# A change to a kernel

A Trainium2 kernel in raw Bass. Each change is traced through the code before it is run; then its result is given, and at the end why.

## The inputs

From the reference program:

~~~python
D_MODEL = 2048
BATCH = 1
SEQ = 256
DEPTH = 2
N_MIXERS = 4
WIDTH = D_MODEL
EPS = 1e-6
CONV_WIDTH = 31
HG_HEAD_DIM = 128
HG_HEADS = WIDTH // HG_HEAD_DIM
HG_CHUNK = 64
DA_HEAD_DIM = 128
DA_HEADS = WIDTH // (2 * DA_HEAD_DIM)
DA_V_DIM = 2 * DA_HEAD_DIM
ROPE_THETA = 500000.0
ROPE_DIM = DA_HEAD_DIM // 4
Q_BLOCK = 128
FN_GROUPS = 8
FN_GROUP_DIM = WIDTH // FN_GROUPS
N_CONV = len(range(0, DEPTH, N_MIXERS))
N_HGRN = len(range(1, DEPTH, N_MIXERS))
N_DIFF = len(range(2, DEPTH, N_MIXERS))
N_FNET = len(range(3, DEPTH, N_MIXERS))
DEPTH_2 = 1
NUM_MIXERS = 2
ATT_HEAD_DIM = 64
ATT_Q_HEADS = D_MODEL // ATT_HEAD_DIM
ATT_KV_HEADS = ATT_Q_HEADS // 8
ATT_GROUP = ATT_Q_HEADS // ATT_KV_HEADS
WINDOW = 128
ATT_BLOCK = WINDOW
ROPE_THETA_2 = 10000.0
QKV_WIDTH = (ATT_Q_HEADS + 2 * ATT_KV_HEADS) * ATT_HEAD_DIM
SSM_D_INNER = 2 * D_MODEL
SSM_HEAD_DIM = 64
SSM_HEADS = SSM_D_INNER // SSM_HEAD_DIM
SSM_GROUPS = 8
SSM_HEADS_PER_GROUP = SSM_HEADS // SSM_GROUPS
def setup_inputs(seed=0):
    out = dict(first_inputs(seed))
    for name, value in second_inputs(seed + 1).items():
        if name != "x":
            out[name + "_2"] = value
    return out
def setup_inputs(seed=0):
    import zlib
    import numpy as np
    out = dict(_drawn_inputs(seed))
    spreads = {}
    factors = {'conv_norm': 3.629,
     'conv_dw_b': 2.884,
     'conv_ln_g': 4.503,
     'conv_ln_b': 5.29,
     'hgrn_o_norm': 5.939,
     'mixer_norm_2': 8.0,
     'ffn_norm_2': 6.002,
     'attn_q_norm_2': 8.0,
     'attn_k_norm_2': 8.0,
     'attn_sinks_2': 41.104}
    for name, (base, spread) in spreads.items():
        noise = np.random.default_rng([zlib.crc32(name.encode()), seed]).standard_normal(out[name].shape)
        drawn = base * np.exp(spread * noise) if base else spread * noise
        out[name] = jnp.asarray(drawn.astype(out[name].dtype))
    for name, factor in factors.items():
        out[name] = (out[name] * factor).astype(out[name].dtype)
    return out
~~~

## The kernel

This version passes the check below. Parts that the changes do not touch are left out, as marked.

~~~python
from contextlib import ExitStack
import numpy as np
import concourse.bass as bass
from concourse import mybir
F32 = mybir.dt.float32
F32R = mybir.dt.float32r
I32 = mybir.dt.int32
ACT = mybir.ActivationFunctionType
ALU = mybir.AluOpType
AX = mybir.AxisListType
P = 128
D = 2048
S = 256
TB = S // P
KT = D // P
GC = 512
CK = 2
CPG = KT // CK
SLOTS = 4
EPS = 1e-6
TAPS = 31
PE_TAPS = 6
DVE_TAPS = TAPS - PE_TAPS
STEPS = DVE_TAPS + 1
ADD_STEP = 14
PAD = TAPS // 2
VP = S + 2 * PAD + 2
HPG = GC // P
HD = 64
QH = D // HD
KVH = QH // 8
D_FF = 5632
FKT = D_FF // P
FJ = D_FF // GC
FCH = FKT // CK
LEVELS = [64, 32, 16, 8, 4, 2, 1]
TWO_PI = 2 * np.pi
LN_MIN = 2.0 ** -64
(R_DWB, R_LNG, R_LNB, R_NORM0, R_NORM1, R_NORM2, R_NORM3, R_F0, R_F1, R_B0, R_B1) = range(TAPS, TAPS + 11)
ROWS = TAPS + 11
# ... lines 41 to 48 left out
        self.last = {k: i for i, (k, c) in enumerate(self.seq) if c == chunks - 1}
# ... lines 50 to 52 left out
    def pair(self, k):
        return (self.pair0 + k) % 2
    def base(self, j):
        return self.chunk0 + j * len(self.seq)
    def done(self, j, k):
        return self.base(j) + self.last[k] + 1
    def use(self, j, k):
        return self.uses0[self.pair(k)] + j * self.uses_per[self.pair(k)] + k // 2
    def end(self, k):
        return self.last[k] + 1
# ... lines 63 to 72 left out
def is_first(j):
    return isinstance(j, int) and j == 0
class Hooks(dict):
    def put(self, tick, step):
        self.setdefault(tick, []).append(step)
        return self
    def later(self, ticks):
        return Hooks({t - ticks: steps for t, steps in self.items() if t >= ticks})
    def with_(self, other):
        for t, steps in other.items():
            self.setdefault(t, []).extend(steps)
        return self
def build(nc, t, out):
    ph = phases()
    ctx = ExitStack()
    with ctx:
        def sb(stack, name, shape, dt=F32):
            return stack.enter_context(nc.sbuf_tensor(name, shape, dt))
        def sem(name):
            return ctx.enter_context(nc.semaphore(name))
# ... lines 93 to 96 left out
        h_hi = sb(ctx, "h_hi", [P, KT, S], F32R)
        h_lo = sb(ctx, "h_lo", [P, KT, S], F32R)
        fg = sb(ctx, "fg", [P, TB, GC])
        ident = sb(ctx, "ident", [P, P])
        feat = sb(ctx, "feat", [P, KT, ROWS])
# ... lines 102 to 122 left out
        y_lo = sb(conv_s, "y_lo", [P, KT, S], F32R)
        vpad = sb(conv_s, "vpad", [P, KT, VP])
        cy = sb(conv_s, "cy", [P, KT, S])
        szt = sb(conv_s, "szt", [P, KT, S])
        atok = sb(conv_s, "atok", [P, TB, GC])
        sg = sb(conv_s, "sg", [P, TB, GC])
        rows = cy[0:ROWS, 0:8, :].rearrange("p a b -> p (a b)")
        ln_std = sb(conv_s, "ln_std", [P, S])
        ln_rstd = sb(conv_s, "ln_rstd", [P, S])
        conv_s.close()
        hs = ExitStack()
        o_all = sb(hs, "o_all", [P, 4, TB, GC])
        qtok = sb(hs, "qtok", [P, TB, GC])
# ... lines 136 to 144 left out
        E = sb(hs, "E", [P, 2, 2, HPG, S])
        ST = sb(hs, "ST", [P, 2, HPG, 2, P])
# ... lines 147 to 160 left out
        PT = sb(yl2, "PT", [P, 2, 3 * P])
# ... lines 162 to 169 left out
        acc = ctx.enter_context(nc.psum_tensor("acc", [P, 2, TB, GC], F32))
        T = ctx.enter_context(nc.psum_tensor("T", [P, 4, 512], F32))
        T01 = T[:, 0:2, :]
        T23 = T[:, 2:4, :]
        raw_in = [sem(f"raw_in{s}") for s in range(SLOTS)]
        hi_ready, split_ready, chunk_used = sem("hi_ready"), sem("split_ready"), sem("chunk_used")
        pair_free = [sem("pair_free0"), sem("pair_free1")]
        small_in, table_in, x_in = sem("small_in"), sem("table_in"), [sem(f"x_in{k}") for k in range(4)]
        const_ready, feat_T, feat_ready = sem("const_ready"), sem("feat_T"), sem("feat_ready")
        lb_diff, lb_ready = sem("lb_diff"), sem("lb_ready")
        x_done = sem("x_done")
        n_sq, n_ms, n_std, n_rstd, n_T, n_hi, n_lo = (sem(f"norm_{s}") for s in ("sq", "ms", "std", "rstd", "T", "hi", "lo"))
        c_a, c_sg, c_v, c_T, c_pad, c_tap = (sem(f"conv_{s}") for s in ("a", "sg", "v", "T", "pad", "tap"))
        c_diag, c_sums = sem("conv_diag"), sem("conv_sums")
        c_z, c_zT, c_zc, c_mean, c_d, c_sq, c_var, c_std, c_n, c_act, c_g, c_hi, c_lo = (
# ... lines 185 to 195 left out
        def rounded(ap):
            return ap.bitcast(F32)
        def flat(ap):
            return ap.rearrange("p a b -> p (a b)")
        def group_columns(k):
            return slice(k * GC, (k + 1) * GC)
        def slots(base, i):
            return base + i, i % SLOTS, base * (16 // SLOTS) + 16 * (i // SLOTS + 1)
        block = ctx.enter_context(nc.Block())
        @block.sync
        def _(sp):
            for k in range(4):
                sp.dma_start(x[:, :, group_columns(k)], t["x"].rearrange("a (b p) d -> p (a b) d", p=P)[:, :, group_columns(k)]
                             ).then_inc(x_in[k], 16)
            def stream(name, j, source):
                base = ph[name].base(j)
                for i, (k, c) in enumerate(ph[name].seq):
                    n, slot, _ = slots(base, i)
                    W, col = source(k)
                    if not (isinstance(n, int) and n < SLOTS):
                        sp.wait_ge(split_ready, n - SLOTS + 1)
                    sp.dma_start(raw[:, slot, :, :], W[c * CK * P:(c + 1) * CK * P, bass.ds(col, GC)]
                                 .rearrange("(k p) n -> p k n", p=P)).then_inc(raw_in[slot], 16)
            W = t["conv_w_in"][0]
            ab = lambda j: stream("conv_ab", j, lambda k: (W, k * D + j * GC))
            ab(0)
            with sp.Fori(1, 4) as j:
                ab(j)
            stream("conv_z", 0, lambda k: (W, 2 * D + k * GC))
            stream("conv_out", 0, lambda k: (t["conv_w_out"][0], k * GC))
            with sp.Fori(0, 4) as j:
                stream("hgrn", j, lambda k: (t["hgrn_w_in"][0], k * D + j * GC))
            stream("hgrn_z", 0, lambda k: (t["hgrn_w_in"][0], 4 * D + k * GC))
            stream("hgrn_out", 0, lambda k: (t["hgrn_w_out"][0], k * GC))
            stream("kv_q", 0, lambda k: (t["attn_w_qkv_2"][0], (k - 1) * GC if k else D))
            stream("att_out", 0, lambda k: (t["attn_w_o_2"][0], k * GC))
            with sp.Fori(0, FJ) as j:
                stream("gate_up", j, lambda k: (t[("ffn_w_gate_2", "ffn_w_up_2")[k]][0], j * GC))
            stream("down", 0, lambda k: (t["ffn_w_down_2"][0], k * GC))
            for k in range(4):
                sp.wait_ge(out_ready, k + 1)
                sp.dma_start(out.rearrange("a (b p) d -> p (a b) d", p=P)[:, :, group_columns(k)],
                             x[:, :, group_columns(k)]).then_inc(out_done, 16)
            sp.wait_ge(out_done, 64)
        @block.gpsimd
        def _(pool):
            nc.gpsimd.memset(eps[:, :], EPS).then_inc(const_ready, 1)
            nc.gpsimd.memset(ones[:, :], 1.0 / D).then_inc(const_ready, 1)
            nc.gpsimd.memset(vpad[:, :, :], 0.0).then_inc(const_ready, 1)
        @block.tensor
        def _(pe):
            def transposes(dst, src, done):
                for q in range(4):
                    for tb in range(TB):
                        at = (q % 2) * S + tb * P
                        last = nc.tensor.transpose(dst[:, q // 2, at:at + P], src[:, tb, q * P:(q + 1) * P], ident[:, :])
                last.then_inc(done, 1)
            def stream(name, j, hi, lo, hooks=None, need=None):
                p = ph[name]
                base = p.base(j)
                for i, (k, c) in enumerate(p.seq):
                    n, slot, _ = slots(base, i)
                    if need is not None and k == 0:
                        need(c)
                    if c == 0 and not (isinstance(p.use(j, k), int) and p.use(j, k) == 0):
                        pe.wait_ge(pair_free[p.pair(k)], 2 * p.use(j, k))
                    pe.wait_ge(split_ready, n + 1)
                    for kk in range(CK):
                        for tb in range(TB):
                            kt = c * CK + kk
                            o, a = acc[:, p.pair(k), tb, :], slice(tb * P, (tb + 1) * P)
                            nc.tensor.matmul(o, hi[:, kt, a], w_hi[:, slot, kk, :], start=kt == 0, stop=False)
                            nc.tensor.matmul(o, hi[:, kt, a], w_lo[:, slot, kk, :], start=False, stop=False)
                            last = nc.tensor.matmul(o, lo[:, kt, a], w_hi[:, slot, kk, :], start=False,
                                                    stop=kt == p.chunks * CK - 1)
                    last.then_inc(chunk_used, 1)
                    for f in (hooks or {}).get(i, ()):
                        f()
            def x_turn(s, k, free=None):
                if s == 0:
                    pe.wait_ge(x_in[k], 16)
                else:
                    pe.wait_ge(x_done, 4 * (s - 1) + k + 1)
                if k and s:
                    pe.wait_ge(n_lo, 4 * s + k)
                elif k > 1:
                    pe.wait_ge(n_lo, k - 1)
                if free is not None:
                    pe.wait_ge(*free)
                transposes(T23 if s == 0 and k % 2 else T01, x[:, :, group_columns(k)], n_T)
            def x_turns(name, s, free):
                at = Hooks()
                for k in range(4):
                    at.put(ph[name].end(k) + (4 if ph[name].last[k] == ph[name].last.get(0, 0) + 2 else 2),
                           lambda k=k: x_turn(s, k, free if k == 0 else None))
                return at
            def normed(s):
                return lambda c: pe.wait_ge(n_lo, 4 * s + c // 2 + 1)
            pe.wait_ge(small_in, 16 * 11)
            for kt in range(KT):
                last = nc.tensor.transpose(T[:, 2 + kt // 8, (kt % 8) * ROWS:(kt % 8 + 1) * ROWS],
                                           rows[:, kt * P:(kt + 1) * P], ident[0:ROWS, 0:ROWS])
            last.then_inc(feat_T, 1)
            x_turn(0, 0)
            pe.wait_ge(feat_ready, 2)
            x_turn(0, 1)
            def v_turn(j):
                pe.wait_ge(c_v, j + 1)
                if not is_first(j):
                    pe.wait_ge(c_pad, 2 * j)
                transposes(T01, atok, c_T)
            def tap_sum(j, q):
                if q == 0:
                    pe.wait_ge(c_pad, 2 * (j + 1))
# ... lines 310 to 318 left out
            def tap_sums(j):
                at = Hooks()
                for q in range(4):
                    at.put(8 + 2 * q, lambda q=q: tap_sum(j, q))
                return at
            def ab(j):
                if is_first(j):
                    stream("conv_ab", j, h_hi, h_lo, Hooks().put(0, lambda: x_turn(0, 2)).put(1, lambda: x_turn(0, 3)), normed(0))
                else:
                    stream("conv_ab", j, h_hi, h_lo, tap_sums(j - 1).put(4, lambda: v_turn(j - 1)))
            ab(0)
            ab(1)
            with pe.Fori(2, 4) as j:
                ab(j)
            def z_turn(k):
                pe.wait_ge(c_z, k + 1)
                if k == 0:
                    pe.wait_ge(c_pad, 8)
                else:
                    pe.wait_ge(c_zc, 2 * k)
                transposes(T01, sg, c_zT)
            def mean(j):
                pe.wait_ge(c_tap, 4 * STEPS * (j + 1) if j == 3 else 4 * (3 * STEPS + ADD_STEP + 1))
                for kt in range(4 * j, 4 * j + 4):
                    last = nc.tensor.matmul(T[:, 2, 0:S], ones[:, :], cy[:, kt, :], start=kt == 0, stop=kt == KT - 1)
                if j == 3:
                    last.then_inc(c_mean, 1)
# ... lines 346 to 360 left out
            stream("conv_out", 0, y_hi, y_lo, x_turns("conv_out", 1, (c_zc, 8)), lambda c: pe.wait_ge(c_lo, c // 2 + 1))
            def turn(j, i, src):
                pe.wait_ge(g_raw, 4 * j + i + 1)
                if i == 2:
                    pe.wait_ge(g_act, 5 * j + 1)
                elif i == 0 and not is_first(j):
                    pe.wait_ge(g_o, 2 * j)
                transposes(T23 if i == 1 else T01, src, g_T)
# ... lines 369 to 390 left out
            def process(j):
                at = Hooks().put(0, lambda: turn(j, 0, qtok)).put(1, lambda: turn(j, 1, aftok)).put(3, lambda: turn(j, 2, abtok))
                for l in range(9):
                    at.put(10 + 2 * l, lambda l=l: level(j, l))
                return at.put(28, lambda: av(j))
            def qaai(j):
                if is_first(j):
                    stream("hgrn", j, h_hi, h_lo, x_turns("conv_out", 1, None).later(32), normed(1))
                else:
                    stream("hgrn", j, h_hi, h_lo, process(j - 1))
# ... lines 401 to 404 left out
            def gated_turn(k):
                pe.wait_ge(g_y, k + 1)
                if k:
                    pe.wait_ge(g_lo, 2 * k)
                transposes(T23, sz, g_yT)
# ... lines 410 to 415 left out
            def k_turn():
                pe.wait_ge(a_rp, 1)
                for h in range(KVH):
                    for tb in range(TB):
                        last = nc.tensor.transpose(T[:, h // 2, (h % 2) * S + tb * P:(h % 2) * S + tb * P + P],
                                                   kdup[:, tb, h, :, :].rearrange("p a b -> p (a b)"), ident[:, :])
                last.then_inc(a_T, 1)
            def q_turn(g):
                pe.wait_ge(a_rp, g + 2)
                pe.wait_ge(a_cp, 2)
                if g:
                    pe.wait_ge(a_ptc, 8 * g)
                transposes(T01, ar, a_T)
# ... lines 429 to 449 left out
            def mix_v(g, i):
                for h in (2 * i, 2 * i + 1):
# ... lines 452 to 455 left out
                    nc.tensor.matmul(o(1), PT[:, h % 2, P:2 * P], v(0), start=True, stop=False)
                    nc.tensor.matmul(o(1), PT[:, h % 2, 2 * P:3 * P], v(1), start=False, stop=True).then_inc(a_o, 1)
            def y_turn(g):
                pe.wait_ge(a_y, g + 1)
                transposes(T23, ay, a_yT)
# ... lines 461 to 474 left out
            def f_turn(j):
                pe.wait_ge(f_y, j + 1)
                if not is_first(j):
                    pe.wait_ge(f_l, 2 * j)
                transposes(T01, fg, f_T)
            def gu(j):
                if is_first(j):
                    stream("gate_up", j, h_hi, h_lo, x_turns("att_out", 3, None).later(32), normed(3))
                else:
                    stream("gate_up", j, h_hi, h_lo, Hooks().put(3, lambda: f_turn(j - 1)))
# ... lines 485 to 487 left out
                gu(j)
            stream("down", 0, f_hi, f_lo, Hooks().put(3, lambda: f_turn(FJ - 1)),
                   lambda c: pe.wait_ge(f_l, 2 * (c // 2 + 1)))
        @block.scalar
        def _(act):
            A = nc.scalar.activation
            for dst, src in ((ident[:, :], t["c_ident"]), (rows[R_NORM0:R_NORM0 + 1, :], t["conv_norm"]),
                             (rows[0:TAPS, :], t["conv_dw"][0]), (rows[R_DWB:R_DWB + 1, :], t["conv_dw_b"]),
                             (rows[R_LNG:R_LNG + 1, :], t["conv_ln_g"]), (rows[R_LNB:R_LNB + 1, :], t["conv_ln_b"]),
                             (rows[R_NORM1:R_NORM1 + 1, :], t["hgrn_norm"]),
                             (rows[R_NORM2:R_NORM2 + 1, :], t["mixer_norm_2"]), (rows[R_NORM3:R_NORM3 + 1, :], t["ffn_norm_2"]),
                             (rows[R_F0:R_F0 + 2, :], t["hgrn_lb_fwd"]), (rows[R_B0:R_B0 + 2, :], t["hgrn_lb_bwd"])):
                act.dma_start(dst, src).then_inc(small_in, 16)
            def tables():
                for dst, src in ((lmask[:, :, :], t["c_lmask"]), (wmask[:, :], t["c_wmask"]),
                                 (inv_freq[:, :], t["c_inv_freq"][0].partition_broadcast(P)),
                                 (onorm[:, :], t["hgrn_o_norm"][0].partition_broadcast(P)),
                                 (qkn[:, 0, :], t["attn_q_norm_2"][0].partition_broadcast(P)),
                                 (qkn[:, 1, :], t["attn_k_norm_2"][0].partition_broadcast(P)),
                                 (sinks[:, :], t["attn_sinks_2"][0].partition_broadcast(P)),
                                 (posi[:, :], t["positions_2"].rearrange("a (b p) -> p (a b)", p=P))):
                    act.dma_start(dst, src, allow_slow_non_contiguous=True).then_inc(table_in, 16)
            def stream(name, j, hooks=None):
                base = ph[name].base(j)
                for i in range(len(ph[name].seq)):
                    n, slot, loads = slots(base, i)
                    act.wait_ge(raw_in[slot], loads)
                    if not (isinstance(n, int) and n < SLOTS):
                        act.wait_ge(chunk_used, n - SLOTS + 1)
                    A(w_hi[:, slot, :, :], raw[:, slot, :, :], ACT.Copy).then_inc(hi_ready, 1)
                    for f in (hooks or {}).get(i, ()):
                        f()
            def evacuate(name, j, k, norm, dst, func=ACT.Copy, done=None):
                act.wait_ge(n_rstd, norm + 1)
                act.wait_ge(chunk_used, ph[name].done(j, k))
                for tb in range(TB):
                    A(dst[:, tb, :], acc[:, ph[name].pair(k), tb, :], func, scale=rs[:, norm, tb:tb + 1]).then_inc(pair_free[ph[name].pair(k)], 1)
                nc.scalar.drain().then_inc(done, 1)
            def x_hi(s, k):
                act.wait_ge(n_T, 4 * s + k + 1)
                bank = 2 * (k % 2) if s == 0 else 0
                for q in range(4):
                    kt = 4 * k + q
                    last = A(h_hi[:, kt, :], T[:, bank + q // 2, (q % 2) * S:(q % 2 + 1) * S], ACT.Copy,
                             scale=feat[:, kt, R_NORM0 + s:R_NORM0 + s + 1])
                last.then_inc(n_hi, 1)
            def x_squares(s, k):
                if s == 0:
                    act.wait_ge(x_in[k], 16)
                else:
                    act.wait_ge(x_done, 4 * (s - 1) + k + 1)
                nc.scalar.drain()
                for tb in range(TB):
                    last = A(fg[:, tb, :], x[:, tb, group_columns(k)], ACT.Square, accum_out=ssq[:, tb, k:k + 1])
                last.then_inc(n_sq, 1)
            def x_std(s):
                if s == 0:
                    act.wait_ge(const_ready, 3)
                act.wait_ge(n_ms, s + 1)
                A(rms[:, 1, :], rms[:, 0, :], ACT.Sqrt, scale=1.0 / D, bias=eps[:, 0:1]).then_inc(n_std, 1)
            def x_norm(name, s):
                at = Hooks()
                for k in range(4):
                    e = ph[name].end(k)
                    at.put(e + 3, lambda k=k: x_squares(s, k)).put(e + 4, lambda k=k: x_hi(s, k))
                return at.put(ph[name].end(3) + 5, lambda: x_std(s))
            act.wait_ge(feat_T, 1)
            for b in range(2):
                A(feat[:, 8 * b:8 * b + 8, :].rearrange("p a b -> p (a b)"), T[:, 2 + b, 0:8 * ROWS], ACT.Copy).then_inc(feat_ready, 1)
            act.wait_ge(feat_ready, 2)
            def bounds_out():
                act.wait_ge(lb_diff, 2)
                for d in range(2):
                    A(lbt[:, d, 1, :], lbt[:, d, 0, :], ACT.Sigmoid, scale=-1.0)
                    A(lbt[:, d, 0, :], lbt[:, d, 0, :], ACT.Sigmoid).then_inc(lb_ready, 1)
            def pad_copy(j):
                act.wait_ge(c_T, j + 1)
                for b in range(2):
                    A(vpad[:, bass.ds(4 * j + 2 * b, 2), PAD:PAD + S], T[:, b, :].rearrange("p (a b) -> p a b", a=2),
                      ACT.Copy).then_inc(c_pad, 1)
            def diagonals(j, q):
                if q >= 2 or not is_first(j):
                    act.wait_ge(c_sums, 4 * j + q - 1)
                for i in range(PE_TAPS):
                    last = A(diag[:, q % 2, i, :], ident[:, :], ACT.Copy,
                             scale=flat(feat[:, bass.ds(4 * j + q, 1), DVE_TAPS + i:DVE_TAPS + i + 1]))
                last.then_inc(c_diag, 1)
            def v_steps(j):
                at = Hooks().put(2, lambda: b_out(j)).put(6, lambda: pad_copy(j))
                for q, tick in enumerate((4, 7, 10, 12)):
                    at.put(tick, lambda q=q: diagonals(j, q))
                return at
            def a_out(j):
                if not is_first(j):
                    act.wait_ge(c_T, j)
                evacuate("conv_ab", j, 0, 0, atok, ACT.Copy, c_a)
            def b_out(j):
                evacuate("conv_ab", j, 1, 0, sg, ACT.Sigmoid, c_sg)
            def ab(j):
                at = Hooks()
                if is_first(j):
                    for k in range(4):
                        at.put(k, lambda k=k: x_hi(0, k)).put(4 + k // 2, lambda k=k: x_squares(0, k))
                    at.put(6, lambda: x_std(0)).put(7, tables).put(12, bounds_out)
                else:
                    at = v_steps(j - 1)
                stream("conv_ab", j, at.put(10, lambda: a_out(j)))
            ab(0)
            ab(1)
            with act.Fori(2, 4) as j:
                ab(j)
            def z_out(k):
                if k:
                    act.wait_ge(c_zT, k)
                evacuate("conv_z", 0, k, 0, sg, ACT.Silu, c_z)
            def z_copy(k):
                act.wait_ge(c_zT, k + 1)
                for b in range(2):
                    A(szt[:, 4 * k + 2 * b:4 * k + 2 * b + 2, :].rearrange("p a b -> p (a b)"), T[:, b, :],
                      ACT.Copy).then_inc(c_zc, 1)
            at = v_steps(3)
            for k in range(3):
                at.put(8 * k + 10, lambda k=k: z_out(k)).put(8 * k + 15, lambda k=k: z_copy(k))
            stream("conv_z", 0, at)
            def layer_norm():
                z_out(3)
                z_copy(3)
                for q in range(4):
                    act.wait_ge(c_d, q + 1)
                    if q >= 2:
                        act.wait_ge(c_var, q - 1)
                    A(flat((atok, sg)[q % 2]), flat(cy[:, 4 * q:4 * q + 4, :]), ACT.Square).then_inc(c_sq, 1)
                act.wait_ge(c_var, 4)
                A(ln_std[:, :], T[:, 3, 0:S], ACT.Sqrt, bias=eps[:, 0:1]).then_inc(c_std, 1)
# ... lines 622 to 624 left out
            def ln_act(q):
                act.wait_ge(c_n, q + 1)
                for kt in range(4 * q, 4 * q + 4):
                    last = A(cy[:, kt, :], cy[:, kt, :], ACT.Silu, scale=feat[:, kt, R_LNG:R_LNG + 1], bias=feat[:, kt, R_LNB:R_LNB + 1])
                last.then_inc(c_act, 1)
            def ln_hi(q):
                act.wait_ge(c_g, q + 1)
                A(y_hi[:, 4 * q:4 * q + 4, :], cy[:, 4 * q:4 * q + 4, :], ACT.Copy).then_inc(c_hi, 1)
            at = Hooks().put(3, layer_norm).put(4, lambda: ln_hi(1)).put(4, lambda: ln_act(2)).put(5, lambda: ln_hi(2))
            at.put(5, lambda: ln_act(3)).put(6, lambda: ln_hi(3))
            stream("conv_out", 0, at.with_(x_norm("conv_out", 1)))
            def raw_out(j, k, dst):
                if not is_first(j):
                    if k < 3:
                        act.wait_ge(g_T, 3 * (j - 1) + k + 1)
                    else:
                        act.wait_ge(g_av, j)
                evacuate("hgrn", j, k, 1, dst, ACT.Copy, g_raw)
            def q_copy(j):
                act.wait_ge(g_T, 3 * j + 1)
                if not is_first(j):
                    act.wait_ge(g_mm, 9 * j)
                A(flat(qT[:, :, :]), flat(T01), ACT.Copy).then_inc(g_act, 1)
# ... lines 648 to 655 left out
            def ln(j, d):
                act.wait_ge(g_aff, 2 * j + d + 1)
                s = Bc[:, :, :] if d == 0 else E[:, 1, 0, :, :]
                A(flat(s), flat(s), ACT.Ln).then_inc(g_act, 1)
            def exp(j, l):
                act.wait_ge(g_D, 8 * j + max(l, 1))
                e = E[:, l % 2, :, :, :].rearrange("p a b c -> p (a b c)")
                A(e, e, ACT.Exp).then_inc(g_E, 1)
            def take(j, l):
                act.wait_ge(g_mm, 9 * j + l + 1)
                if l == 0 and not is_first(j):
                    act.wait_ge(g_av, j)
                A(ST[:, l, :, :, :].rearrange("p a b c -> p (a b c)"), flat(T01), ACT.Copy).then_inc(g_S, 1)
            def o_out(j):
                act.wait_ge(g_av, j + 1)
                A(flat(E[:, 1, 0, :, :]), flat(T01), ACT.Copy).then_inc(g_o, 1)
                A(flat(E[:, 1, 1, :, :]), flat(T01), ACT.Square).then_inc(g_o, 1)
            def o_std(j):
                act.wait_ge(g_ss, j + 1)
                A(ssh[:, 1, :], ssh[:, 0, :], ACT.Sqrt, scale=1.0 / P, bias=eps[:, 0:1]).then_inc(g_std, 1)
# ... lines 676 to 683 left out
            def qaai(j):
                at = x_norm("conv_out", 1).later(32) if is_first(j) else Hooks().put(0, lambda: raw_out(j - 1, 3, vtok)).with_(process(j - 1))
                for k, dst in enumerate((qtok, aftok, abtok)):
                    at.put(8 * k + 10, lambda k=k, dst=dst: raw_out(j, k, dst))
                stream("hgrn", j, at)
# ... lines 689 to 692 left out
            def hz_out(k):
                if k:
                    act.wait_ge(g_yT, k)
                evacuate("hgrn_z", 0, k, 1, sz, ACT.Silu, g_z)
            def hz_hi(k):
                act.wait_ge(g_yT, k + 1)
                for b in range(2):
                    A(flat(y_hi[:, 4 * k + 2 * b:4 * k + 2 * b + 2, :]), T[:, 2 + b, :], ACT.Copy).then_inc(g_hi, 1)
# ... lines 701 to 704 left out
            def sines():
                act.wait_ge(a_ang, 1)
                A(cs[:, 0, :, :].rearrange("p a b -> p (a b)"), ang[:, 0, :, :].rearrange("p a b -> p (a b)"), ACT.Sin)
                A(cs[:, 1, :, :].rearrange("p a b -> p (a b)"), ang[:, 1, :, :].rearrange("p a b -> p (a b)"), ACT.Sin).then_inc(a_cs, 1)
# ... lines 709 to 716 left out
            def q_std(g):
                act.wait_ge(a_ss, g + 2)
                w = 2 * KVH if g < 0 else 16
                A(ast[:, 1, 0:w], ast[:, 0, 0:w], ACT.Sqrt, scale=1.0 / HD, bias=eps[:, 0:1]).then_inc(a_std, 1)
            def qk_copy(g):
                act.wait_ge(a_T, g + 2)
                dst = kT if g < 0 else aqT
                for b in range(2):
                    A(flat(dst[:, 2 * b:2 * b + 2, :]), T[:, b, :], ACT.Copy).then_inc(a_cp, 1)
# ... lines 726 to 734 left out
            def p_copy(g, i):
                for h in (2 * i, 2 * i + 1):
                    act.wait_ge(a_pt, 8 * g + h + 1)
                    if 8 * g + h >= 2:
                        act.wait_ge(a_o, 8 * g + h - 1)
                    A(PT[:, h % 2, :], T[:, h % 2, 0:3 * P], ACT.Copy).then_inc(a_ptc, 1)
            def y_out_hi(g):
                act.wait_ge(a_yT, g + 1)
                for b in range(2):
                    A(flat(y_hi[:, 4 * g + 2 * b:4 * g + 2 * b + 2, :]), T[:, 2 + b, :], ACT.Copy).then_inc(a_hi, 1)
# ... lines 745 to 763 left out
            def g_out(j):
                if not is_first(j):
                    act.wait_ge(f_T, j)
                evacuate("gate_up", j, 0, 3, fg, ACT.Silu, f_g)
            def f_hi_out(j):
                act.wait_ge(f_T, j + 1)
                for b in range(2):
                    A(f_hi[:, bass.ds(4 * j + 2 * b, 2), :], T[:, b, :].rearrange("p (a b) -> p a b", a=2),
                      ACT.Copy).then_inc(f_h, 1)
            def gu(j):
                at = x_norm("att_out", 3).later(32) if is_first(j) else Hooks().put(5, lambda: f_hi_out(j - 1))
                stream("gate_up", j, at.put(10, lambda: g_out(j)))
# ... lines 776 to 781 left out
        def _(dve):
            V = nc.vector
            TT = nc.vector.tensor_tensor
            STT = nc.vector.scalar_tensor_tensor
            def settle():
                return nc.vector.drain()
            def stream(name, j, hooks=None):
                base = ph[name].base(j)
                for i in range(len(ph[name].seq)):
                    n, slot, _ = slots(base, i)
                    dve.wait_ge(hi_ready, n + 1)
                    TT(w_lo[:, slot, :, :], raw[:, slot, :, :], rounded(w_hi[:, slot, :, :]), ALU.subtract).then_inc(split_ready, 1)
                    for f in (hooks or {}).get(i, ()):
                        f()
            def low(dst, src, hi, done):
                TT(dst, src, rounded(hi), ALU.subtract).then_inc(done, 1)
            def x_lo(s, k):
                dve.wait_ge(n_hi, 4 * s + k + 1)
                bank = 2 * (k % 2) if s == 0 else 0
                for q in range(4):
                    kt = 4 * k + q
                    last = STT(out=h_lo[:, kt, :], in0=T[:, bank + q // 2, (q % 2) * S:(q % 2 + 1) * S],
                               scalar=feat[:, kt, R_NORM0 + s:R_NORM0 + s + 1], in1=rounded(h_hi[:, kt, :]),
                               op0=ALU.mult, op1=ALU.subtract)
                last.then_inc(n_lo, 1)
            def residual(name, k):
                dve.wait_ge(chunk_used, ph[name].done(0, k))
                for tb in range(TB):
                    TT(x[:, tb, group_columns(k)], acc[:, ph[name].pair(k), tb, :], x[:, tb, group_columns(k)],
                       ALU.add).then_inc(pair_free[ph[name].pair(k)], 1)
                settle().then_inc(out_ready if name == "down" else x_done, 1)
            def x_sums(s):
                dve.wait_ge(n_sq, 4 * (s + 1))
                V.tensor_reduce(rms[:, 0, :], ssq[:, :, :], AX.X, ALU.add).then_inc(n_ms, 1)
            def x_rstd(s):
                dve.wait_ge(n_std, s + 1)
                V.reciprocal(rs[:, s, :], rms[:, 1, :]).then_inc(n_rstd, 1)
            def x_norm(name, s):
                at = Hooks()
                for k in range(4):
                    e = ph[name].end(k)
                    at.put(e + 2, lambda k=k: residual(name, k)).put(e + 5, lambda k=k: x_lo(s, k))
                return at.put(ph[name].end(3) + 4, lambda: x_sums(s)).put(ph[name].end(3) + 6, lambda: x_rstd(s))
            def v_out(j):
                dve.wait_ge(c_a, j + 1)
                dve.wait_ge(c_sg, j + 1)
                TT(atok[:, :, :], atok[:, :, :], sg[:, :, :], ALU.mult).then_inc(c_v, 1)
            def taps(j, part, parts):
                n = 4 * STEPS
                for i in range(part * n // parts, (part + 1) * n // parts):
                    step, q = i // 4, i % 4
                    kt = bass.ds(4 * j + q, 1)
                    y = flat(cy[:, kt, :])
                    if i == 0:
                        dve.wait_ge(c_pad, 2 * (j + 1))
                    elif step:
                        dve.wait_ge(c_tap, j * n + i - 3)
                    if step == ADD_STEP:
                        dve.wait_ge(c_sums, 4 * j + 2 * (q // 2) + 2)
                        TT(y, y, T[:, 2 + q // 2, (q % 2) * S:(q % 2 + 1) * S], ALU.add).then_inc(c_tap, 1)
                        continue
                    tap = step - (step > ADD_STEP)
                    v = flat(vpad[:, kt, tap:tap + S])
                    w = flat(feat[:, kt, tap:tap + 1])
                    if step == 0:
                        V.tensor_scalar(y, v, w, flat(feat[:, kt, R_DWB:R_DWB + 1]), ALU.mult, ALU.add).then_inc(c_tap, 1)
                    else:
                        STT(out=y, in0=v, scalar=w, in1=y, op0=ALU.mult, op1=ALU.add).then_inc(c_tap, 1)
            def bounds_in():
                for d, (r0, r1) in enumerate(((R_F0, R_F1), (R_B0, R_B1))):
                    TT(lbt[:, d, 0, :], feat[:, :, r1], feat[:, :, r0], ALU.subtract).then_inc(lb_diff, 1)
            def ab(j, oldest):
                at = Hooks()
                if is_first(j):
                    for k in range(4):
                        at.put(k, lambda k=k: x_lo(0, k))
                    at.put(5, lambda: x_sums(0)).put(6, lambda: x_rstd(0)).put(8, bounds_in)
                else:
                    at.put(3, lambda: v_out(j - 1))
                    for c in range(8):
                        if not oldest:
                            at.put(c, lambda c=c: taps(j - 2, 8 + c, 16))
                        at.put(8 + c, lambda c=c: taps(j - 1, c, 16))
                stream("conv_ab", j, at)
            dve.wait_ge(feat_ready, 2)
            ab(0, False)
            ab(1, True)
            with dve.Fori(2, 4) as j:
                ab(j, False)
            at = Hooks().put(3, lambda: v_out(3))
            for c in range(8):
# ... lines 873 to 876 left out
            def block_of(q):
                return cy[:, 4 * q:4 * q + 4, :]
# ... lines 879 to 892 left out
            def ln_gate(q):
                dve.wait_ge(c_zc, 8)
                dve.wait_ge(c_act, q + 1)
                TT(block_of(q), block_of(q), szt[:, 4 * q:4 * q + 4, :], ALU.mult).then_inc(c_g, 1)
            def ln_lo(q):
                dve.wait_ge(c_hi, q + 1)
                low(y_lo[:, 4 * q:4 * q + 4, :], block_of(q), y_hi[:, 4 * q:4 * q + 4, :], c_lo)
# ... lines 900 to 904 left out
            def affine(j, d):
# ... lines 906 to 914 left out
                s = s[:, :, :].rearrange("p a b -> p (a b)")
                V.tensor_scalar(s, s, LN_MIN, None, ALU.max).then_inc(g_aff, 1)
            def scans(j):
                dve.wait_ge(g_act, 5 * j + 5)
# ... lines 919 to 924 left out
            def halves(a, c):
                v = a.rearrange("p h (b two c) -> p (h b) two c", two=2, c=c)
                return v[:, :, 0, :], v[:, :, 1, :]
            def bounds(c):
                n = HPG * S // (2 * c)
                f = halves(Bc[:, :, :], c)[0][:, :, c - 1:c]
                b = halves(Xc[:, :, :], c)[1][:, :, 0:1]
                return f.to_broadcast([P, n, c]), b.to_broadcast([P, n, c])
            def width(l):
                return P if l == 0 else LEVELS[l - 2]
# ... lines 935 to 970 left out
            def o_norm(j):
                dve.wait_ge(g_o, 2 * (j + 1))
                V.tensor_reduce(ssh[:, 0, :], E[:, 1, 1, :, :].rearrange("p a (b c) -> p (a b) c", c=P), AX.X, ALU.add).then_inc(g_ss, 1)
# ... lines 974 to 992 left out
            def qaai(j):
                stream("hgrn", j, x_norm("conv_out", 1).later(32) if is_first(j) else process(j - 1))
# ... lines 995 to 998 left out
            def gate(k):
                dve.wait_ge(g_on, k + 1)
                dve.wait_ge(g_z, k + 1)
                TT(sz[:, :, :], sz[:, :, :], o_all[:, k, :, :], ALU.mult).then_inc(g_y, 1)
            def z_lo(k):
                for b in range(2):
                    dve.wait_ge(g_hi, 2 * k + b + 1)
                    kk = slice(4 * k + 2 * b, 4 * k + 2 * b + 2)
                    low(flat(hy_lo[:, kk, :]), T[:, 2 + b, :], flat(y_hi[:, kk, :]), g_lo)
# ... lines 1008 to 1050 left out
            def sums(g):
                dve.wait_ge(a_sq, g + 2)
                nh = KVH if g < 0 else 8
                V.tensor_reduce(ast[:, 0, 0:TB * nh].rearrange("p (a b) -> p a b", a=TB),
                                asq[:, :, 0:nh * HD].rearrange("p a (b c) -> p a b c", c=HD), AX.X, ALU.add).then_inc(a_ss, 1)
# ... lines 1056 to 1115 left out
            def y_low(g):
                for b in range(2):
                    dve.wait_ge(a_hi, 2 * g + b + 1)
                    kk = slice(4 * g + 2 * b, 4 * g + 2 * b + 2)
                    low(flat(hy_lo[:, kk, :]), T[:, 2 + b, :], flat(y_hi[:, kk, :]), a_lo)
# ... lines 1121 to 1138 left out
            def f_lo_out(j):
                for b in range(2):
                    dve.wait_ge(f_h, 2 * j + b + 1)
                    kk = bass.ds(4 * j + 2 * b, 2)
                    low(f_lo[:, kk, :], T[:, b, :].rearrange("p (a b) -> p a b", a=2), f_hi[:, kk, :], f_l)
            def gu(j):
                stream("gate_up", j, x_norm("att_out", 3).later(32) if is_first(j) else
                       Hooks().put(2, lambda: u_out(j - 1)).put(6, lambda: f_lo_out(j - 1)))
# ... lines 1147 to 1154 left out
            residual("down", 3)
def constants():
    i = np.arange(P)
    levels = np.stack([((i[:, None] // (2 * c)) == (i[None] // (2 * c))) & ((i[:, None] // c) != (i[None] // c))
                       for c in LEVELS], 1).astype(np.int32)
    q, k = i[:, None], i[None]
    allowed = np.concatenate([k <= q, k > q, k <= q], 1)
    wmask = np.where(allowed, 0.0, -1e30).astype(np.float32)
    inv = (np.float32(10000.0) ** (-np.arange(0, HD, 2, dtype=np.float32) / np.float32(HD))).astype(np.float32)
    return {"c_ident": np.eye(P, dtype=np.float32), "c_lmask": levels, "c_wmask": wmask, "c_inv_freq": inv[None]}
_INS = ["x", "conv_norm", "conv_w_in", "conv_dw", "conv_dw_b", "conv_ln_g", "conv_ln_b", "conv_w_out", "hgrn_norm",
        "hgrn_w_in", "hgrn_lb_fwd", "hgrn_lb_bwd", "hgrn_o_norm", "hgrn_w_out", "positions_2", "mixer_norm_2",
        "ffn_norm_2", "attn_w_qkv_2", "attn_q_norm_2", "attn_k_norm_2", "attn_sinks_2", "attn_w_o_2", "ffn_w_gate_2",
        "ffn_w_up_2", "ffn_w_down_2"]
def kernel(**inputs):
    import concourse.bacc as _bacc
    from concourse.bass_utils import run_bass_kernel_spmd as _run
    nc = _bacc.Bacc("TRN2", target_bir_lowering=False, num_devices=1)
    arrays, handles = {}, {}
    given = {name: np.ascontiguousarray(inputs[name]) for name in _INS} | constants()
    for name, a in given.items():
        arrays[f"in_{name}_dram"] = a
        handles[name] = nc.dram_tensor(f"in_{name}_dram", a.shape, mybir.dt.from_np(a.dtype), kind="ExternalInput").ap()
    out = nc.dram_tensor("out_0_dram", (1, S, D), F32, kind="ExternalOutput").ap()
    build(nc, handles, out)
    r = _run(nc, [arrays], core_ids=[0])
    return r.results[0]["out_0_dram"]
~~~

## The check

Each version is built for the chip and then run in the instruction-level simulator with its race detector on. The run must end, and the outputs must be finite and agree with the reference within bounds. A version can fail by a data race, a semaphore race, a deadlock, NaN or inf, wrong values, a read of memory that it has not written, or a refusal by the build. The simulator fills memory that was never written with NaN and refuses most reads of bytes that still belong to an earlier tile.

## Change 1, to the kernel above

~~~diff
--- before.py
+++ after.py
@@ -126,7 +126,7 @@
         szt = sb(conv_s, "szt", [P, KT, S])
         atok = sb(conv_s, "atok", [P, TB, GC])
         sg = sb(conv_s, "sg", [P, TB, GC])
-        rows = cy[0:ROWS, 0:8, :].rearrange("p a b -> p (a b)")
+        xT = szt
         ln_std = sb(conv_s, "ln_std", [P, S])
         ln_rstd = sb(conv_s, "ln_rstd", [P, S])
         conv_s.close()
@@ -175,7 +175,7 @@
         hi_ready, split_ready, chunk_used = sem("hi_ready"), sem("split_ready"), sem("chunk_used")
         pair_free = [sem("pair_free0"), sem("pair_free1")]
         small_in, table_in, x_in = sem("small_in"), sem("table_in"), [sem(f"x_in{k}") for k in range(4)]
-        const_ready, feat_T, feat_ready = sem("const_ready"), sem("feat_T"), sem("feat_ready")
+        const_ready, feat_in, xT_in = sem("const_ready"), sem("feat_in"), [sem(f"xT_in{k}") for k in range(4)]
         lb_diff, lb_ready = sem("lb_diff"), sem("lb_ready")
         x_done = sem("x_done")
         n_sq, n_ms, n_std, n_rstd, n_T, n_hi, n_lo = (sem(f"norm_{s}") for s in ("sq", "ms", "std", "rstd", "T", "hi", "lo"))
@@ -204,12 +204,16 @@
         block = ctx.enter_context(nc.Block())
         @block.sync
         def _(sp):
-            for k in range(4):
+            def turned_in(k):
+                sp.dma_start(xT[:, 4 * k:4 * k + 4, :], t["x_turned"][:, 4 * k:4 * k + 4, :]).then_inc(xT_in[k], 16)
+            def x_rows_in(k):
                 sp.dma_start(x[:, :, group_columns(k)], t["x"].rearrange("a (b p) d -> p (a b) d", p=P)[:, :, group_columns(k)]
                              ).then_inc(x_in[k], 16)
-            def stream(name, j, source):
+            def stream(name, j, source, hooks=None):
                 base = ph[name].base(j)
                 for i, (k, c) in enumerate(ph[name].seq):
+                    for f in (hooks or {}).get(i, ()):
+                        f()
                     n, slot, _ = slots(base, i)
                     W, col = source(k)
                     if not (isinstance(n, int) and n < SLOTS):
@@ -217,7 +221,12 @@
                     sp.dma_start(raw[:, slot, :, :], W[c * CK * P:(c + 1) * CK * P, bass.ds(col, GC)]
                                  .rearrange("(k p) n -> p k n", p=P)).then_inc(raw_in[slot], 16)
             W = t["conv_w_in"][0]
-            ab = lambda j: stream("conv_ab", j, lambda k: (W, k * D + j * GC))
+            def ab(j):
+                at = Hooks()
+                if is_first(j):
+                    for k in range(4):
+                        at.put(k, lambda k=k: turned_in(k)).put(4, lambda k=k: x_rows_in(k))
+                stream("conv_ab", j, lambda k: (W, k * D + j * GC), at)
             ab(0)
             with sp.Fori(1, 4) as j:
                 ab(j)
@@ -272,17 +281,12 @@
                     for f in (hooks or {}).get(i, ()):
                         f()
             def x_turn(s, k, free=None):
-                if s == 0:
-                    pe.wait_ge(x_in[k], 16)
-                else:
-                    pe.wait_ge(x_done, 4 * (s - 1) + k + 1)
-                if k and s:
+                pe.wait_ge(x_done, 4 * (s - 1) + k + 1)
+                if k:
                     pe.wait_ge(n_lo, 4 * s + k)
-                elif k > 1:
-                    pe.wait_ge(n_lo, k - 1)
                 if free is not None:
                     pe.wait_ge(*free)
-                transposes(T23 if s == 0 and k % 2 else T01, x[:, :, group_columns(k)], n_T)
+                transposes(T01, x[:, :, group_columns(k)], n_T)
             def x_turns(name, s, free):
                 at = Hooks()
                 for k in range(4):
@@ -291,15 +295,9 @@
                 return at
             def normed(s):
                 return lambda c: pe.wait_ge(n_lo, 4 * s + c // 2 + 1)
-            pe.wait_ge(small_in, 16 * 11)
-            for kt in range(KT):
-                last = nc.tensor.transpose(T[:, 2 + kt // 8, (kt % 8) * ROWS:(kt % 8 + 1) * ROWS],
-                                           rows[:, kt * P:(kt + 1) * P], ident[0:ROWS, 0:ROWS])
-            last.then_inc(feat_T, 1)
-            x_turn(0, 0)
-            pe.wait_ge(feat_ready, 2)
-            x_turn(0, 1)
             def v_turn(j):
+                if is_first(j):
+                    pe.wait_ge(small_in, 16)
                 pe.wait_ge(c_v, j + 1)
                 if not is_first(j):
                     pe.wait_ge(c_pad, 2 * j)
@@ -323,7 +321,7 @@
                 return at
             def ab(j):
                 if is_first(j):
-                    stream("conv_ab", j, h_hi, h_lo, Hooks().put(0, lambda: x_turn(0, 2)).put(1, lambda: x_turn(0, 3)), normed(0))
+                    stream("conv_ab", j, h_hi, h_lo, None, normed(0))
                 else:
                     stream("conv_ab", j, h_hi, h_lo, tap_sums(j - 1).put(4, lambda: v_turn(j - 1)))
             ab(0)
@@ -491,14 +489,10 @@
         @block.scalar
         def _(act):
             A = nc.scalar.activation
-            for dst, src in ((ident[:, :], t["c_ident"]), (rows[R_NORM0:R_NORM0 + 1, :], t["conv_norm"]),
-                             (rows[0:TAPS, :], t["conv_dw"][0]), (rows[R_DWB:R_DWB + 1, :], t["conv_dw_b"]),
-                             (rows[R_LNG:R_LNG + 1, :], t["conv_ln_g"]), (rows[R_LNB:R_LNB + 1, :], t["conv_ln_b"]),
-                             (rows[R_NORM1:R_NORM1 + 1, :], t["hgrn_norm"]),
-                             (rows[R_NORM2:R_NORM2 + 1, :], t["mixer_norm_2"]), (rows[R_NORM3:R_NORM3 + 1, :], t["ffn_norm_2"]),
-                             (rows[R_F0:R_F0 + 2, :], t["hgrn_lb_fwd"]), (rows[R_B0:R_B0 + 2, :], t["hgrn_lb_bwd"])):
-                act.dma_start(dst, src).then_inc(small_in, 16)
+            act.dma_start(feat[:, :, :], t["features"]).then_inc(feat_in, 16)
+            act.dma_start(ident[:, :], t["c_ident"]).then_inc(small_in, 16)
             def tables():
+                act.wait_ge(small_in, 16)
                 for dst, src in ((lmask[:, :, :], t["c_lmask"]), (wmask[:, :], t["c_wmask"]),
                                  (inv_freq[:, :], t["c_inv_freq"][0].partition_broadcast(P)),
                                  (onorm[:, :], t["hgrn_o_norm"][0].partition_broadcast(P)),
@@ -524,12 +518,14 @@
                     A(dst[:, tb, :], acc[:, ph[name].pair(k), tb, :], func, scale=rs[:, norm, tb:tb + 1]).then_inc(pair_free[ph[name].pair(k)], 1)
                 nc.scalar.drain().then_inc(done, 1)
             def x_hi(s, k):
-                act.wait_ge(n_T, 4 * s + k + 1)
-                bank = 2 * (k % 2) if s == 0 else 0
+                if s == 0:
+                    act.wait_ge(xT_in[k], 16)
+                else:
+                    act.wait_ge(n_T, 4 * (s - 1) + k + 1)
                 for q in range(4):
                     kt = 4 * k + q
-                    last = A(h_hi[:, kt, :], T[:, bank + q // 2, (q % 2) * S:(q % 2 + 1) * S], ACT.Copy,
-                             scale=feat[:, kt, R_NORM0 + s:R_NORM0 + s + 1])
+                    src = xT[:, kt, :] if s == 0 else T[:, q // 2, (q % 2) * S:(q % 2 + 1) * S]
+                    last = A(h_hi[:, kt, :], src, ACT.Copy, scale=feat[:, kt, R_NORM0 + s:R_NORM0 + s + 1])
                 last.then_inc(n_hi, 1)
             def x_squares(s, k):
                 if s == 0:
@@ -541,8 +537,6 @@
                     last = A(fg[:, tb, :], x[:, tb, group_columns(k)], ACT.Square, accum_out=ssq[:, tb, k:k + 1])
                 last.then_inc(n_sq, 1)
             def x_std(s):
-                if s == 0:
-                    act.wait_ge(const_ready, 3)
                 act.wait_ge(n_ms, s + 1)
                 A(rms[:, 1, :], rms[:, 0, :], ACT.Sqrt, scale=1.0 / D, bias=eps[:, 0:1]).then_inc(n_std, 1)
             def x_norm(name, s):
@@ -551,10 +545,7 @@
                     e = ph[name].end(k)
                     at.put(e + 3, lambda k=k: x_squares(s, k)).put(e + 4, lambda k=k: x_hi(s, k))
                 return at.put(ph[name].end(3) + 5, lambda: x_std(s))
-            act.wait_ge(feat_T, 1)
-            for b in range(2):
-                A(feat[:, 8 * b:8 * b + 8, :].rearrange("p a b -> p (a b)"), T[:, 2 + b, 0:8 * ROWS], ACT.Copy).then_inc(feat_ready, 1)
-            act.wait_ge(feat_ready, 2)
+            act.wait_ge(feat_in, 16)
             def bounds_out():
                 act.wait_ge(lb_diff, 2)
                 for d in range(2):
@@ -587,8 +578,9 @@
                 at = Hooks()
                 if is_first(j):
                     for k in range(4):
-                        at.put(k, lambda k=k: x_hi(0, k)).put(4 + k // 2, lambda k=k: x_squares(0, k))
-                    at.put(6, lambda: x_std(0)).put(7, tables).put(12, bounds_out)
+                        at.put(k, lambda k=k: x_hi(0, k)).put(6 + k // 2, lambda k=k: x_squares(0, k))
+                    at.put(8, lambda: x_std(0)).put(9, tables).put(12, bounds_out)
+                    act.wait_ge(const_ready, 3)
                 else:
                     at = v_steps(j - 1)
                 stream("conv_ab", j, at.put(10, lambda: a_out(j)))
@@ -797,10 +789,10 @@
                 TT(dst, src, rounded(hi), ALU.subtract).then_inc(done, 1)
             def x_lo(s, k):
                 dve.wait_ge(n_hi, 4 * s + k + 1)
-                bank = 2 * (k % 2) if s == 0 else 0
                 for q in range(4):
                     kt = 4 * k + q
-                    last = STT(out=h_lo[:, kt, :], in0=T[:, bank + q // 2, (q % 2) * S:(q % 2 + 1) * S],
+                    src = xT[:, kt, :] if s == 0 else T[:, q // 2, (q % 2) * S:(q % 2 + 1) * S]
+                    last = STT(out=h_lo[:, kt, :], in0=src,
                                scalar=feat[:, kt, R_NORM0 + s:R_NORM0 + s + 1], in1=rounded(h_hi[:, kt, :]),
                                op0=ALU.mult, op1=ALU.subtract)
                 last.then_inc(n_lo, 1)
@@ -855,7 +847,7 @@
                 if is_first(j):
                     for k in range(4):
                         at.put(k, lambda k=k: x_lo(0, k))
-                    at.put(5, lambda: x_sums(0)).put(6, lambda: x_rstd(0)).put(8, bounds_in)
+                    at.put(7, lambda: x_sums(0)).put(8, lambda: x_rstd(0)).put(9, bounds_in)
                 else:
                     at.put(3, lambda: v_out(j - 1))
                     for c in range(8):
@@ -863,7 +855,7 @@
                             at.put(c, lambda c=c: taps(j - 2, 8 + c, 16))
                         at.put(8 + c, lambda c=c: taps(j - 1, c, 16))
                 stream("conv_ab", j, at)
-            dve.wait_ge(feat_ready, 2)
+            dve.wait_ge(feat_in, 16)
             ab(0, False)
             ab(1, True)
             with dve.Fori(2, 4) as j:
@@ -1162,16 +1154,22 @@
     wmask = np.where(allowed, 0.0, -1e30).astype(np.float32)
     inv = (np.float32(10000.0) ** (-np.arange(0, HD, 2, dtype=np.float32) / np.float32(HD))).astype(np.float32)
     return {"c_ident": np.eye(P, dtype=np.float32), "c_lmask": levels, "c_wmask": wmask, "c_inv_freq": inv[None]}
-_INS = ["x", "conv_norm", "conv_w_in", "conv_dw", "conv_dw_b", "conv_ln_g", "conv_ln_b", "conv_w_out", "hgrn_norm",
-        "hgrn_w_in", "hgrn_lb_fwd", "hgrn_lb_bwd", "hgrn_o_norm", "hgrn_w_out", "positions_2", "mixer_norm_2",
-        "ffn_norm_2", "attn_w_qkv_2", "attn_q_norm_2", "attn_k_norm_2", "attn_sinks_2", "attn_w_o_2", "ffn_w_gate_2",
+_INS = ["x", "conv_w_in", "conv_w_out", "hgrn_w_in", "hgrn_o_norm", "hgrn_w_out", "positions_2",
+        "attn_w_qkv_2", "attn_q_norm_2", "attn_k_norm_2", "attn_sinks_2", "attn_w_o_2", "ffn_w_gate_2",
         "ffn_w_up_2", "ffn_w_down_2"]
+_ROWS = ["conv_dw", "conv_dw_b", "conv_ln_g", "conv_ln_b", "conv_norm", "hgrn_norm", "mixer_norm_2", "ffn_norm_2",
+         "hgrn_lb_fwd", "hgrn_lb_bwd"]
+def turned(a):
+    return np.ascontiguousarray(a.reshape(a.shape[0], KT, P).transpose(2, 1, 0))
+def laid_out(inputs):
+    rows = np.concatenate([np.asarray(inputs[name]).reshape(-1, D) for name in _ROWS])
+    return {"features": turned(rows), "x_turned": turned(np.asarray(inputs["x"])[0])}
 def kernel(**inputs):
     import concourse.bacc as _bacc
     from concourse.bass_utils import run_bass_kernel_spmd as _run
     nc = _bacc.Bacc("TRN2", target_bir_lowering=False, num_devices=1)
     arrays, handles = {}, {}
-    given = {name: np.ascontiguousarray(inputs[name]) for name in _INS} | constants()
+    given = {name: np.ascontiguousarray(inputs[name]) for name in _INS} | laid_out(inputs) | constants()
     for name, a in given.items():
         arrays[f"in_{name}_dram"] = a
         handles[name] = nc.dram_tensor(f"in_{name}_dram", a.shape, mybir.dt.from_np(a.dtype), kind="ExternalInput").ap()
~~~

### Trace

1. The diff, in order.
- `rows` (over `cy`) goes; `xT = szt` names the `[P, KT, S]` tile.
- Semaphores `feat_T` and `feat_ready` go; `feat_in` and four `xT_in` come.
- SP: `turned_in(k)` and `x_rows_in(k)` become hooks at ticks 0..3 and 4 of the first `conv_ab`.
- PE: `x_turn` loses s == 0; the feature transposes and the first turns go; `v_turn` gains `small_in >= 16` for j = 0; `ab(0)` has no hooks.
- ACT: one load of `feat`, one of `ident`; `tables` waits on `small_in`; `x_hi` reads `xT` for s = 0 and counts `n_T` from s - 1; `const_ready` moves before the stream; squares go to 6 and 7, std to 8, tables to 9.
- DVE: `x_lo` reads `xT` for s = 0; sums 7, rstd 8, bounds 9; it waits on `feat_in`.
- Host: `_ROWS`, `turned`, `laid_out`, and a shorter `_INS`.

2. Does the host layout match the row indices? `_ROWS` gives conv_dw at 0..30, dw_b 31, ln_g 32, ln_b 33, conv_norm 34, hgrn_norm 35, mixer_norm_2 36, ffn_norm_2 37, lb_fwd 38 and 39, lb_bwd 40 and 41. `range(TAPS, TAPS + 11)` assigns R_DWB 31, R_LNG 32, R_LNB 33, R_NORM0..3 34..37, R_F0 and R_F1 38 and 39, R_B0 and R_B1 40 and 41. The old loads show one row for each norm, two for each bound and 31 for `conv_dw[0]`, so 42 rows, equal to ROWS. The sequence agrees item by item.

3. Is the turn itself right? `a.reshape(R, KT, P).transpose(2, 1, 0)` puts `a[r, kt*128 + p]` at `[p, kt, r]`. The old transposes of `rows[:, kt*P:(kt+1)*P]` made `feat[p, kt, r]`, the same. For x, `[p, kt, s] = x[s, kt*128 + p]`. The old path put column block q of group k at kt = 4k + q with token tb*128 + p. It matches. `x_turned` is `[128, 16, 256]`, and its slice `4k:4k+4` fits `xT`.

4. Who writes `szt` around the early reads? Printed writes are `turned_in` and `z_copy(k)`, the latter at `8 * k + 15` of `conv_z` for k = 0..2 and in `layer_norm` for k = 3. Does `z_copy(0)` race with `x_lo(0, 0..3)` on DVE? PE waits `n_lo >= c // 2 + 1` in `ab(0)`, reaching 4 at c = 6, then increments `chunk_used`; ACT waits on `chunk_used` for every later chunk. So DVE's reads precede ACT's overwrite through PE. ACT's own reads lie far earlier on its strict FIFO and have been consumed by DVE through `n_hi`. Lines 102 to 122 are left out, so an overlap of the outer tiles cannot be read; `szt` is its own allocation within `conv_s`, whose overlay `hs` is used after conv. The new bytes are ordered on both sides.

5. Who orders the DMA into `xT` before its reads? ACT: `act.wait_ge(xT_in[k], 16)`, one DMA per semaphore, so 16 is complete; the Trainium skill's page on DMA says that only the full count means all data landed. DVE: `n_hi >= k + 1` follows ACT's wait. `feat` is waited on by both ACT and DVE with `feat_in >= 16`. PE takes no printed operand from `feat`.

6. Run the first `conv_ab` for a cycle. SP: turned 0, load 0, turned 1, load 1, up to load 3, then four x loads, then `split_ready >= 1` for load 4. The x loads wait for nothing. ACT: `const_ready >= 3` from Pool, which waits for nothing; copy 0; `x_hi(0,0)`. DVE: split 0, then `x_lo(0,0)` on `n_hi >= 1`. PE chunk 0: `n_lo >= 1`, `split_ready >= 1`, `chunk_used` 1. ACT copy 4 needs `chunk_used >= 1`; copy 6 needs 3, thus PE chunk 2 with `n_lo >= 2`, given at DVE tick 1. Copy 10 needs 7, thus chunk 6 with `n_lo >= 4`, given at tick 3. Nothing circles here.

7. Do the moved norm steps meet each other? ACT tick 6: squares 0 and 1; tick 7: squares 2 and 3, so `n_sq` = 4. DVE tick 7: split 7 needs `hi_ready >= 8`, which ACT's copy 7 gives before its hooks, then `x_sums` on `n_sq >= 4`. ACT copy 8 needs `chunk_used >= 5`, thus split 4, long past; then `x_std` on `n_ms >= 1`. DVE tick 8: `hi_ready >= 9` comes from copy 8, before `x_std`; then `x_rstd` on `n_std >= 1`. ACT tick 10: `a_out` needs `n_rstd >= 1` and `done(0, 0)`. `phases` is partly left out, but `a_out` stays at tick 10 as before. Its rstd comes from DVE tick 8, which needs nothing from ACT beyond tick 8. `bounds_in` at DVE tick 9 needs only `hi_ready >= 10`; ACT waits at 12. These meet in the required direction.

8. Does anything read `x` without `x_in`? ACT's squares wait on `x_in[k]` for all four groups. DVE's `residual` comes after its `n_sq >= 4`; PE's `x_turn(1, k)` follows `x_done`. Removing PE's own `x_in` waits leaves each later reader ordered through these.

9. Counts of `n_T`: four fewer increments. For s = 1, k = 0, PE makes it 1 and `x_hi` waits for 4*0 + 0 + 1 = 1; for s = 3, k = 3, the wait is 12 and the twelfth turn gives 12. `n_hi` and `n_lo` still start with four for s = 0, so `4 * s + k + 1` stands, as do PE's `4 * s + k` and `normed`. The PSUM index of later turns starts at bank 0 both before and after.

10. `ident` readers. PE's first printed use is now `v_turn(0)` at tick 4 of `ab(1)`, after `small_in >= 16`; the later loop's calls start with j = 1. `tap_sums(0)` starts at tick 8. ACT's `diagonals(0, q)` come after `tables` in `ab(0)` waited on the same value. So no reader starts before that DMA has landed.

11. Pool's constants: `eps` and `vpad` are touched by ACT after `const_ready >= 3`, now earlier than before. PE's `ones` in `mean` follows through `c_pad` and `c_tap`. T01 and T23: with the startup writes gone, `v_turn(0)` is the first into T01 and has no older reader; `tap_sum` (partly left out) finds T23 unused.

12. Operand rules: `x_lo` has two SBUF tensors and an SBUF scalar, all from partition 0, so the quadrant hang in the Trainium skill's page on VectorE does not apply. `x_hi` reads fp32 in SBUF, legal on ScalarE. No SBUF tile is added. The net gain is three semaphores; the full total is not printed. The loads have 128 partitions and contiguous runs.

13. Weighing: no fault was found. The riskiest new access is `xT` over `szt`, closed by `xT_in[k]` before the reads, and by PE's `n_lo` wait with ACT's `chunk_used` wait before `z_copy`. What remains is the left-out text: a hidden user of a removed name or of `n_T`. The forecast is a pass.

Verdict before the run: it passes the check (chance of passing: 90 in 100).

### Result

The version passed the check.

## Why change 1 passed

A near version failed with a data race:

~~~text
RaceCondition: Single-core race (core 0)
READ(ident) without proper synchronization with prior op WRITE(ident) that updates small_in to 16, but this READ only waited on small_in >= 0. The prior op is SDMA packets on HWDGE queue of Activation (qActDynamicHW) engines 0,1,2,3,4,5,6,7,8,9,10,11,12,13,14,15 (#1 on engine 0).
Prior Instruction I-9196 : ACT DMACopy out=[dt.float32@ident_set:[[128, 128], [1, 128]]] in=[dt.float32@in_c_ident_dram_set:[[128, 128], [1, 128]]] queue=qActDynamicHW mode=Copy oob_is_err=True cce_op=AluOpType.bypass single_packet=False ant_dge_precooked=True  update:S[small_in]+=16
[cut]
~~~

From that version to this one:

~~~diff
--- before.py
+++ after.py
@@ -493,4 +493,5 @@
             act.dma_start(ident[:, :], t["c_ident"]).then_inc(small_in, 16)
             def tables():
+                act.wait_ge(small_in, 16)
                 for dst, src in ((lmask[:, :, :], t["c_lmask"]), (wmask[:, :], t["c_wmask"]),
                                  (inv_freq[:, :], t["c_inv_freq"][0].partition_broadcast(P)),
~~~

Dropping the startup transposes removed the order that protected `ident`. Before the change, PE waited for `small_in` at `16 * 11`, then incremented `feat_T`, and ACT passed `act.wait_ge(feat_T, 1)` before any later work. In the near version `ident` is loaded on its own, and of its two startup loads ACT waits only for the one that raises `feat_in`, which is not that of `ident`.

ACT reads `ident` in `diagonals`: `A(diag[:, q % 2, i, :], ident[:, :], ACT.Copy, ...)`, first at tick 4 of `ab(1)`. PE's own `pe.wait_ge(small_in, 16)` in `v_turn(0)` does not cover this: ACT waits on that turn's `c_T` first in `pad_copy(0)`, at tick 6. The line that holds it is `act.wait_ge(small_in, 16)` in `tables`, run at tick 9 of `ab(0)`.

The near version lacks only that line. Its message names the `ident` DMA on `qActDynamicHW` and a READ that "only waited on small_in >= 0". The reader's name is cut; it is likely the copy in `diagonals`.

The deciding rule, from the message and the Trainium skill's DMA page: a DMA is complete for a reader once its full semaphore count has been waited for, and its issue alone does not show that. Issuing it from ACT's queue gives ACT no such order. The elapsed time before tick 4 gives none either.

The trace in hindsight. The forecast was right. Step 10 decided it: it placed `diagonals(0, q)` after `tables`, which waits on `small_in`, and PE's first use after its own wait. The near version's race is what that step closes, though step 13 ranked `xT` over `szt` as the riskier access. Recounted: 42 feature rows, a net three semaphores, twelve `n_T` increments by s = 3, and `n_lo` at 4 for c = 6. Steps 4, 7, 11 and 12 rested partly on left-out lines (other tiles, `phases`, `tap_sum`, the full semaphore total); the pass settles their doubts for the simulator, as it does step 13's about a hidden user of a removed name or of `n_T`. It settles nothing about the chip.

To carry over. When startup work is removed, list every tile whose load its waits also covered, and find for each reading engine a completion wait, direct or through another engine, before its first read. Having issued the DMA does not replace one.
